# A change to a kernel

A Trainium2 kernel in raw Bass. Each change is traced through the code before it is run; then its result is given, and at the end why.

## The inputs

From the reference program:

~~~python
D_MODEL = 1024
BATCH = 1
SEQ = 1024
DEPTH = 1
D_MIX = D_MODEL
D_A = D_MIX // 2
D_B = D_MIX - D_A
CHUNK = 128
H_A = 4
HD_A = D_A // H_A
H_B = 4
HD_B = D_B // H_B
CONV_W = 31
D_FF = 4 * D_MODEL
IN_COLS = 2 * D_A + 2 * D_B
EPS = 1e-6
DEPTH_2 = 2
N_A_LAYERS = DEPTH_2 // 2
N_B_LAYERS = DEPTH_2 - N_A_LAYERS
QB = 128
DA_HEAD_DIM = 64
DA_HEADS = D_MODEL // (2 * DA_HEAD_DIM)
DA_QK = DA_HEADS * 2 * DA_HEAD_DIM
DA_V = DA_HEADS * 2 * DA_HEAD_DIM
DA_IN = 2 * DA_QK + DA_V + DA_V
LAMBDA_INIT = tuple(0.8 - 0.6 * math.exp(-0.3 * l) for l in range(N_A_LAYERS))
SB_HEAD_DIM = 64
SB_HEADS = D_MODEL // SB_HEAD_DIM
SB_W = SB_HEADS * SB_HEAD_DIM
SB_IN = SB_W + SB_W
ROPE_THETA = 500000.0
ROT_DIM = DA_HEAD_DIM // 4
RMS_EPS = 1e-6
_drawn_inputs = setup_inputs
def setup_inputs(seed=0):
    out = dict(first_inputs(seed))
    for name, value in second_inputs(seed + 1).items():
        if name != "x":
            out[name + "_2"] = value
    return out
def setup_inputs(seed=0):
    import zlib
    import numpy as np
    out = dict(_drawn_inputs(seed))
    spreads = {}
    factors = {'sgu_ln_g': 3.856,
     'sgu_ln_b': 8.0,
     'conv_ln_b': 4.939,
     'a_norm_2': 4.021,
     'a_q_norm_2': 8.0,
     'a_k_norm_2': 8.0,
     'a_lq1_2': 7.542,
     'a_lk1_2': 5.4,
     'a_lk2_2': 4.772,
     'a_subln_2': 6.245,
     'kv_norm_2': 7.005,
     'b_norm_2': 7.102}
    for name, (base, spread) in spreads.items():
        noise = np.random.default_rng([zlib.crc32(name.encode()), seed]).standard_normal(out[name].shape)
        drawn = base * np.exp(spread * noise) if base else spread * noise
        out[name] = __import__('jax').numpy.asarray(drawn.astype(out[name].dtype))
    for name, factor in factors.items():
        out[name] = (out[name] * factor).astype(out[name].dtype)
    return out
~~~

## The kernel

This version passes the check below. Parts that the changes do not touch are left out, as marked.

~~~python
import math
from contextlib import ExitStack
import concourse.bass as bass
from concourse import mybir
F32 = mybir.dt.float32
F16 = mybir.dt.float16
BF16 = mybir.dt.bfloat16
I32 = mybir.dt.int32
ALU = mybir.AluOpType
ACT = mybir.ActivationFunctionType
AX = mybir.AxisListType
P = 128
S = 1024
# ... lines 14 to 22 left out
ROWS = {"norm1": 0, "norm2": 8, "final_g": 16, "a_norm_2": 24, "kv_norm_2": 32, "b_norm_2": 40,
# ... lines 24 to 27 left out
NORM = {"norm1": 0, "norm2": 1, "a_norm_2": 3, "kv_norm_2": 4, "b_norm_2": 5}
# ... lines 29 to 31 left out
    def up(self, *key, by=1):
        self.n += by
        self.value[key] = self.n
        return self.sem, by
    def at(self, *key):
        return self.sem, self.value.get(key, 1)
# ... lines 38 to 40 left out
    def then_inc(self, sem, by):
        return self
# ... lines 43 to 45 left out
    def wait_ge(self, sem, value):
        if sem and self.passed.get(sem.name, 0) < value:
            self.passed[sem.name] = value
            if self.engine:
                self.engine.wait_ge(sem, value)
# ... lines 51 to 64 left out
    def tensor_tensor(self, *a):
        return self.engine.tensor_tensor(*a) if self.engine else Nothing()
# ... lines 67 to 89 left out
        self.turn, self.place, self.held, self.before, self.emptied = 0, {}, {}, {}, {}
# ... lines 91 to 104 left out
        up = signal.up(*mark)
# ... lines 106 to 120 left out
MEASURE, CONVERT = {}, {}
for _i in range(7, 38):
    if _i not in (28, 29):
        MEASURE[_i, 1], CONVERT[_i, 2] = _i + 2, _i + 2
for _i in (*range(7, 28), 30, 31, 32, 33, 35):
    del MEASURE[_i, 1], CONVERT[_i, 2]
for _j, _m, _c in ((7, None, (6, 7)), (8, (7, 2), (7, 3)), (9, (7, 7), (8, 1)),
# ... lines 128 to 135 left out
    if _m:
        MEASURE[_m] = _j
LOW = {(_i, _at + 1): _j for (_i, _at), _j in CONVERT.items() if (_i, _at) != (35, 8) and (_i, _at) != (30, 8)}
LOW[36, 1], LOW[31, 1] = 37, 32
SEVEN = range(9, 21, 2)
SECOND, SECOND_LOW = {(_i - 1, 7): _i for _i in SEVEN}, {(_i - 1, 8): _i for _i in SEVEN}
BOUNDED = (24, 25, 26, 27, 30)
def block_kernel(nc, A):
    ctx = ExitStack()
    with ctx:
# ... lines 146 to 148 left out
        def sig(name):
            if name not in signals:
                signals[name] = Signal(ctx.enter_context(nc.semaphore("s_" + name)))
            return signals[name]
        R0 = sb("R0", [P, 8192])
        R1 = sb("R1", [P, 8192])
        R2 = sb("R2", [P, 8192])
        R3 = sb("R3", [P, 4096 + 4 * (S + PAD)])
        RG = sb("RG", [P, 16384])
# ... lines 158 to 209 left out
        SUM = RG[:, 4096:5120].rearrange("p (k n) -> p k n", k=4)
# ... lines 211 to 215 left out
        def quarter(a, low, right):
            return a.rearrange("p (k n) -> p k n", k=8)[:, 4 * low:4 * low + 4, 256 * right:256 * right + 256]
        def seven_w(p, s):
            tile = seven_tile(s)
            return {1: quarter(tile, 0, 0), 2: quarter(tile, 1, 0), 3: seven_extra(s, 2), 4: quarter(tile, 1, 1),
                    5: seven_extra(s, 0), 6: seven_extra(s, 1), 7: quarter(tile, 0, 1)}[p]
# ... lines 222 to 229 left out
        def w_raw(i):
            return RG[:, 12288:16384] if i == 1 else RG[:, 0:4096]
# ... lines 232 to 249 left out
        def flat(name):
            a = A[{"norm1": "norm1_g", "norm2": "norm2_g"}.get(name, name)]
# ... lines 252 to 274 left out
        SQC = R0[:, 0:4096].rearrange("p (m n) -> p m n", m=4)
        tap_diagonals = R0[:, 4096:6144].rearrange("p (w q) -> p w q", w=16)
        gated_abs = R0[:, 6144:8192].bitcast(F16).rearrange("p (j n) -> p j n", j=8)
        gated_sums = mx[:, 16:24]
        MH = [a.bitcast(F16).rearrange("p (s k n) -> p s k n", s=2, k=4) for a in (R3[:, 0:4096], R2[:, 0:4096])]
        SQ3 = R3[:, 4096:8192].rearrange("p (k n) -> p k n", k=8)
        DGM = [OV[:, 512 * n:512 * n + 512].rearrange("p (t q) -> p t q", t=4) for n in range(2)]
        SQ2 = R2[:, 0:4096].rearrange("p (k n) -> p k n", k=8)
        SQ2n = R2[:, 4096:8192].rearrange("p (k n) -> p k n", k=8)
        FT = R2[:, 0:4096].rearrange("p (k n) -> p k n", k=4)
        FH = [R3[:, 4096 * i:4096 * i + 4096].bitcast(F16).rearrange("p (s k n) -> p s k n", s=2, k=4)
              for i in range(2)]
        SQF = [SQ2n, SQ1]
        raw_half = [SQ3, SQ2n]
        T1, T2, T3, T4 = SQ3[:, 0:4, :], SQ2n[:, 4:8, :], SQ2n[:, 0:4, :], SQ3[:, 4:8, :]
        T3H = OV[:, 0:2048].bitcast(F16).rearrange("p (s k n) -> p s k n", s=2, k=4)
        T1H = R2[:, 4096:6144].bitcast(F16).rearrange("p (s k n) -> p s k n", s=2, k=4)
        T4H = R2[:, 6144:8192].bitcast(F16).rearrange("p (s k n) -> p s k n", s=2, k=4)
        def seven_h(p, k, s):
            if p in (1, 2, 3):
                return h_rhs(k + (0, 4, 4)[p - 1], p // 3, s)
            if p == 6:
                return h_rhs(k, 1, s)
            return {4: T4H, 5: T1H, 7: T3H}[p][:, s, k, :]
        def sum_half(j, s):
            if j == 2:
                return HT[:, 4:8, 0, s, :, :].rearrange("p t k q -> p k t q")
            return {1: T1H, 3: T3H, 4: T4H}[j][:, s, :, :].rearrange("p k (t q) -> p k t q", t=4)
        def sum_raw(j):
            return {1: T1, 2: T2, 3: T3, 4: T4}[j].rearrange("p k (t q) -> p k t q", t=4)
        def squares_at(name, n, k, j=0):
            if name == "final":
                return SQF[n][:, j if k == 0 else 2 + 3 * j + (k - 1) % 3, :]
            if name == "norm2" and n == 0:
                return SQ3[:, k, :]
            return (SQ2, SQ2n)[n][:, k, :]
# ... lines 311 to 389 left out
        def tensor(e):
            full = sig("bank_full")
# ... lines 392 to 418 left out
            def bound(i):
                b = banks.take(("bound", i))
                e.wait_ge(*sig("w_peak").at(i))
                e.wait_ge(*banks.free(("bound", i)))
                e.matmul(b[:, 0:1], ones[:, :], w_col(i, 0), start=True, stop=True).then_inc(*full.up("bound", i))
            def feed(i, use):
                if CONVERT.get((i, use)) in BOUNDED:
                    bound(CONVERT[i, use])
            def h_ready(name, n):
                if name == "norm1":
                    return lambda k: sig("bank_dve").at("ht", n, k)
                return lambda k: sig("h_low").at(name, n, k)
# ... lines 431 to 630 left out
            for z, (n, c, mi) in enumerate(out_order):
                if z == 10:
                    sums("norm2", 0)
                if z == 11:
                    spread("norm2", 0)
                out_part(1, n, c, mi, range(3, 4) if z < 6 else range(4))
            def up(c):
                for z, (mi, n) in enumerate(half_first):
                    if c == 0 and z == 2:
                        spread("norm2", 1)
                    product_t(UP[c], mi, n, h_rhs, ("up", c, mi, n), ready=h_ready("norm2", n),
                              between=(lambda: sums("norm2", 1)) if (c, z) == (0, 1) else None)
            def up_seven(c):
                i = UP[c]
                for p in (1, 2, 6, 5, 7, 4, 3):
                    for m in range(2):
# ... lines 647 to 657 left out
                        if p in (5, 6, 7, 4):
                            e.wait_ge(*sig("t_low").at({5: 1, 6: 2, 7: 3, 4: 4}[p]))
# ... lines 660 to 867 left out
            for u in range(1, N + 2):
                if u == 1:
                    scores([3])
                elif 2 < u < N - 1:
                    if sb_groups[u + 1][0] < 4:
                        scores([u + 1])
                    elif u % 2:
# ... lines 875 to 931 left out
        def vector(e):
            full, step = sig("bank_full"), sig("dve_step")
            def measure(i):
                e.wait_ge(*sig("raw1" if i == 1 else "raw").at(i))
                e.tensor_reduce(w_col(i, 0), w_raw(i), AX.X, ALU.max,
                                apply_absolute_value=True).then_inc(*sig("w_peak").up(i))
# ... lines 938 to 942 left out
                e.tensor_scalar(inv.bitcast(I32), inv.bitcast(I32), EXPONENT, None,
                                ALU.bitwise_and).then_inc(*step.up())
                e.wait_ge(*step.last())
                return e.reciprocal(f, inv)
            def low_half(high, low, src, f):
                return e.scalar_tensor_tensor(low, src, f, high, ALU.mult, ALU.subtract)
            def seven_low(i, j):
                e.wait_ge(*sig("w_high").at(i, j))
                up = sig("weight").up(i) if j == 2 else sig("seven_low").up(i, j)
                if j == "tile":
                    low_half(seven_tile(0), seven_tile(1), w_raw(i), w_col(i, 2)).then_inc(*up)
# ... lines 954 to 959 stand in the diff
                    e.wait_ge(*full.at(*key))
                    power(w_inv(i), w_col(i, 2), banks.ap(key)[:, 0:1], key=key).then_inc(*sig("w_factor").up(i))
                    return
                e.wait_ge(*sig("w_top").at(i))
                power(w_inv(i), w_col(i, 2), w_col(i, 1), 12 if i in SEVEN else 14).then_inc(*sig("w_factor").up(i))
            def convert(i):
                factor(i)
                convert_low(i)
            def first_peak(j):
                e.wait_ge(*(sig("raw").at(0, 1) if j else sig("raw0").at(0, 0)))
                up = sig("w_peak").up(0) if j else step.up()
                e.tensor_reduce(w_col(0, j), w_raw(0)[:, 2048 * j:2048 * j + 2048], AX.X, ALU.max,
                                apply_absolute_value=True).then_inc(*up)
                if j == 0:
                    e.wait_ge(*step.last())
                    e.tensor_scalar(w_col(0, 0), w_col(0, 0), TINY, None, ALU.max).then_inc(*sig("w_peak").up(0, 0))
# ... lines 976 to 982 left out
                e.reciprocal(w_col(0, 2), w_inv(0)).then_inc(*sig("w_factor").up(0))
            def first_low(q):
                e.wait_ge(*sig("w_high").at(0, q))
                s, a = w_slot(0), 1024 * q
                low_half(s[:, a:a + 1024], s[:, 4096 + a:5120 + a], w_raw(0)[:, a:a + 1024], w_col(0, 2)).then_inc(
                    *(sig("weight").up(0) if q == 3 else sig("weight").up(0, q)))
            def convert_low(i):
                e.wait_ge(*sig("w_high").at(i))
                s = w_slot(i)
                low_half(s[:, 0:4096], s[:, 4096:8192], w_raw(i), w_col(i, 2)).then_inc(*sig("weight").up(i))
# ... lines 993 to 1005 stand in the diff
            def scale(i, inv, j=0):
                e.wait_ge(*sig("weight").at(i))
                e.tensor_tensor(w_scale(i, j), w_inv(i), inv, ALU.mult).then_inc(*sig("w_scale").up(i, j))
            def h_scale(i, norm):
                at = NORM[norm]
                scale(i, HINV[:, at:at + 1])
            def inverse(name, n):
                e.wait_ge(*sig("root").at(name, n))
                e.reciprocal(rs[:, 4 * n:4 * n + 4], st[:, 4 * n:4 * n + 4]).then_inc(*step.up())
            def diagonal(before, key, r):
# ... lines 1016 to 1021 left out
            def normalize(name, n, X, raw, ks=range(8)):
                e.wait_ge(*full.at("spread", name, n))
                b = banks.ap(("spread", name, n))
                for k in ks:
                    if name == "b_norm_2" and (k >= 4 or n):
                        e.wait_ge(*(sig("h_low").at(name, n, k - 4) if k >= 4 else sig("h_low").at(name, 0, k + 4)))
                    up = banks.empty([("spread", name, n)], sig("h_raw"), name, n, k) if k == 7 else sig("h_raw").up(name, n, k)
                    e.scalar_tensor_tensor(raw(k), X[:, k, cols512(n)], gain(name, k), b, ALU.mult, ALU.mult).then_inc(*up)
                    if k:
                        normalize_low(name, n, raw, k - 1)
                if k == 7:
                    normalize_low(name, n, raw, 7)
            def normalize_low(name, n, raw, k):
                e.wait_ge(*sig("h_high").at(name, n, k))
                e.tensor_tensor(HT[:, 4 * n:4 * n + 4, k // 4, 1, k % 4, :], tokens4(raw(k)), HT[:, 4 * n:4 * n + 4, k // 4, 0, k % 4, :],
                                ALU.subtract).then_inc(*sig("h_low").up(name, n, k))
            def residual(X, k, n, key, i, j=0):
# ... lines 1039 to 1041 left out
                e.scalar_tensor_tensor(x, banks.ap(key), w_scale(i, j), x, ALU.mult,
                                       ALU.add).then_inc(*banks.empty([key], sig("bank_dve"), *key))
            def bank_low(key, dst):
                e.wait_ge(*sig("bank_high").at(*key))
                e.scalar_tensor_tensor(dst, banks.ap(key), 2.0 ** -20, bank_high(key), ALU.mult,
                                       ALU.subtract).then_inc(*banks.empty([key], sig("bank_dve"), *key))
# ... lines 1048 to 1075 left out
            def tokens_low(n, k):
                key = ("ht", n, k)
                e.wait_ge(*sig("ht_high").at(n, k))
                e.scalar_tensor_tensor(HT[:, 4 * n:4 * n + 4, k // 4, 1, k % 4, :], tokens4(banks.ap(key)), gain("norm1", k),
                                       HT[:, 4 * n:4 * n + 4, k // 4, 0, k % 4, :], ALU.mult, ALU.subtract).then_inc(
# ... lines 1081 to 1111 left out
            def run_taps(k):
                for m, w in taps_order[taken[0]:taken[0] + k]:
                    first = turned_taps if m == 3 else 0
                    if w == first + 1:
                        e.wait_ge(*sig("glu").at(m, 1))
                        e.tensor_scalar(MIX[:, 4 + m, :], G[:, m, first:first + S], tap(first, m), gain("conv_b", m),
                                        ALU.mult, ALU.add).then_inc(*sig("conv_dve").up(m, first))
                    e.wait_ge(*sig("conv_dve").at(m, w - 1))
                    e.scalar_tensor_tensor(MIX[:, 4 + m, :], G[:, m, w:w + S], tap(w, m), MIX[:, 4 + m, :], ALU.mult,
                                           ALU.add).then_inc(*sig("conv_dve").up(m, w))
# ... lines 1122 to 1133 left out
            for j in range(3):
# ... lines 1135 to 1138 left out
                else:
                    e.scalar_tensor_tensor(bias_parts, bias_part, ident[0:3, j:j + 1], bias_parts, ALU.mult,
                                           ALU.add).then_inc(*step.up())
                if j < 2:
                    e.tensor_tensor(bias, bias, bias_part, ALU.subtract).then_inc(*step.up())
# ... lines 1144 to 1150 left out
            e.tensor_tensor(col(28), col(28), col(27), ALU.add).then_inc(*step.up())
# ... lines 1152 to 1183 left out
            e.tensor_tensor_reduce(LB0[:, 128:192], LB0[:, 128:192], LB0[:, 192:256], 1.0, 0.0, ALU.mult, ALU.add,
                                   lamt[:, 0:1])
            e.tensor_tensor_reduce(LB0[:, 256:320], LB0[:, 256:320], LB0[:, 320:384], 1.0, 0.0, ALU.mult, ALU.add,
                                   lamt[:, 1:2]).then_inc(*sig("lambda_sums").up())
            def attention_gains():
                e.wait_ge(*sig("lambda_exp").at())
                e.tensor_scalar(lamt[:, 4:5], lamt[:, 3:4], -LAM0, None, ALU.add).then_inc(*step.up())
                e.wait_ge(*step.last())
                e.tensor_tensor(lamt[:, 5:6], lamt[:, 4:5], lamt[:, 2:3], ALU.subtract).then_inc(*step.up())
# ... lines 1193 to 1217 left out
            for t in range(NT):
                e.wait_ge(*sig("v_stats").at(t))
                e.scalar_tensor_tensor(V[:, t, :], V[:, t, :], bna[:, t, 0:1], lng, ALU.subtract,
# ... lines 1221 to 1224 left out
            for t in range(NT):
                e.wait_ge(*sig("v_gain").at(t))
                e.wait_ge(*step.last())
                e.scalar_tensor_tensor(V[:, t, :], V[:, t, :], rs[:, 16 + t:17 + t], lnb, ALU.mult,
                                       ALU.add).then_inc(*sig("v_norm").up(t))
# ... lines 1230 to 1287 left out
            def out_residual(part, n, c, mi):
# ... lines 1289 to 1291 left out
                e.scalar_tensor_tensor(x, banks.ap(key), col(31 + c) if part else w_scale(4 + c), x, ALU.mult,
                                       ALU.add).then_inc(*banks.empty([key], sig("bank_dve"), *key))
# ... lines 1294 to 1325 left out
            for z, (n, c, mi) in enumerate(out_order):
                if mi == 0 and n == 0:
                    out_scale(1, c)
                if z == 10:
                    inverse("norm2", 0)
                    diagonal(None, ("norm2", 0), 0)
# ... lines 1332 to 1334 left out
                if 11 <= z < 15:
                    normalize("norm2", 0, XT, lambda k: SQ3[:, k, :], range(2 * z - 22, 2 * z - 20))
            def ff_square(c, z):
                mi, n = half_first[z]
                v = FT[:, mi, cols512(n)]
                e.wait_ge(*sig("bank_act").at("up", c, mi, n))
                e.tensor_tensor_reduce(v, v, v, 1.0, 0.0, ALU.mult, ALU.max,
                                       col(96 + 8 * (c % 2) + z)).then_inc(*sig("ff_square").up(c, z))
            def up(c):
                for z in range(8):
                    if c == 0 and z == 1:
                        inverse("norm2", 1)
                        diagonal(("norm2", 0), ("norm2", 1), 4)
# ... lines 1348 to 1355 stand in the diff
                        ff_square(c, y)
                e.wait_ge(*sig("ff_square").last())
                e.tensor_reduce(col(112 + c % 2), col(96 + 8 * (c % 2), 8), AX.X,
                                ALU.max).then_inc(*sig("ff_peak").up(c))
            def up_sum(c, p, m):
                mi, n = {2: (m, 0), 5: (2 + m, 1), 4: (2 + m, 0), 3: (m, 1)}[p]
                held = FT[:, mi, cols512(n)] if p != 5 else FT[:, mi, cols512(0)]
                key = ("up", c, 5, m) if p == 3 else ("up", c, p, m)
                e.wait_ge(*full.at("up", c, p, m))
                e.wait_ge(*sig("up_copy").at(c, {2: 1, 5: 7, 4: 7, 3: 6}[p], m))
                up = sig("up_sum").up(c, p, m) if p == 5 else banks.empty([key], sig("up_sum"), c, p, m)
                e.tensor_tensor(FT[:, mi, cols512(n)], banks.ap(key), held, ALU.add).then_inc(*up)
# ... lines 1368 to 1374 left out
            def up_seven(c):
                for g in range(14):
                    feed(UP[c], g + 1)
                    if g == 0:
                        h_scale(UP[c], "norm2")
# ... lines 1380 to 1382 left out
                        up_square(c, 2, g - 4)
                    if g in (8, 9):
                        up_sum(c, 5, g - 8)
                    if g in (10, 11):
                        up_sum(c, 4, g - 10)
                        up_square(c, 5, g - 10)
                    if g in (12, 13):
                        up_sum(c, 3, g - 12)
                        up_square(c, 4, g - 12)
                up_square(c, 3, 0)
                up_square(c, 3, 1)
# ... lines 1394 to 1399 stand in the diff
            def split_f(c):
                e.wait_ge(*sig("ff_top").at(c))
                power(col(59 + c % 2), col(114 + c % 2), col(121 + c % 2)).then_inc(*sig("ff_factor").up(c))
                for n in range(2):
                    e.wait_ge(*sig("f_high").at(c, n))
                    low_half(FH[c % 2][:, 0, :, cols512(n)], FH[c % 2][:, 1, :, cols512(n)], FT[:, :, cols512(n)],
                             col(114 + c % 2)).then_inc(*sig("f_low").up(c, n))
            def down(key, use):
                _, c, mi, n = key
                feed(DOWN[c], use)
                if use == 1:
# ... lines 1411 to 1428 left out
                e.wait_ge(*full.at("spread", "final_g", n))
                b = banks.ap(("spread", "final_g", n))
                for k in ks:
                    x = XT[:, k, cols512(n)]
                    up_ = banks.empty([("spread", "final_g", n)], sig("final_x"), n, k) if k == 7 else sig("final_x").up(n, k)
                    e.scalar_tensor_tensor(tokens4(x), tokens4(x), gain("final_g", k), tokens4(b), ALU.mult,
                                           ALU.mult).then_inc(*up_)
            up(0)
            split_f(0)
            up(1)
            e.wait_ge(*full.at("spread", "norm2", 1))
# ... lines 1440 to 1447 stand in the diff
                up_seven(c)
            for j, key in enumerate(ff_end[0]):
                if j == 3:
                    split_f(7)
                down(key, j + 1)
            for j, key in enumerate(ff_end[1]):
                down(key, j + 1)
            for j, key in enumerate(ff_end[2]):
                if j == 6:
                    final_factors(0)
                    diagonal(("norm2", 1), ("a_norm_2", 0), 8)
# ... lines 1459 to 1462 left out
            def qk_norm(u):
# ... lines 1464 to 1471 left out
                e.tensor_reduce(oss[:, 0:8], g3(sqb), AX.X, ALU.add).then_inc(*sig("qk_sum").up(u))
# ... lines 1473 to 1484 left out
            def qk_low(u):
                key = ("qt", u)
                e.wait_ge(*sig("qk_high").at(u))
                e.tensor_tensor(qk_dst(u, 1), banks.ap(key).rearrange("p (h q) -> p h q", h=4), qk_dst(u, 0),
                                ALU.subtract).then_inc(*banks.empty([key], sig("bank_dve"), *key))
# ... lines 1490 to 1519 left out
            for t in range(NT):
                if t == 0:
                    h_scale(28, "a_norm_2")
                    h_scale(29, "a_norm_2")
                    measure(30)
# ... lines 1525 to 1541 left out
            def finish_mean(bt4):
# ... lines 1543 to 1547 left out
                e.scalar_tensor_tensor(m, l1, EPS * P, m, ALU.mult, ALU.add).then_inc(*sig("o_mean").up(bt4))
# ... lines 1549 to 1579 left out
            for u in range(N + 4):
                if u < da_first:
                    top(u, (0, 1))
                elif u < N:
                    top(u, (0,))
                    top(u, (1,))
                if 1 <= u < N + 1:
# ... lines 1587 to 1597 left out
                    for x in range(n):
                        ax = a[:, w * x:w * x + w]
                        join = e.scalar_tensor_tensor(ax, a2[:, w * x:w * x + w], ro[:, x:x + 1], ax, ALU.mult, ALU.add)
                    join.then_inc(*sig("joined_a").up(v))
                if 3 <= u < N + 3 and da_groups[u - 3][1][-1] % 4 == 3:
# ... lines 1603 to 1611 left out
                    e.tensor_reduce(oss2[:, c0:c0 + 4], sqb.rearrange("p (h e) -> p h e", h=4), AX.X,
                                    ALU.add).then_inc(*sig("o_sum").up(i, g))
                if da_first <= u < da_first + 8:
                    j = u - da_first
                    e.wait_ge(*sig("raw").at(31))
                    e.tensor_reduce(col(112 + j), w_raw(31)[:, 512 * j:512 * j + 512], AX.X, ALU.max,
                                    apply_absolute_value=True).then_inc(*step.up())
                if u == da_first + 8:
                    e.wait_ge(*step.last())
                    e.tensor_reduce(w_col(31, 0), col(112, 8), AX.X, ALU.max).then_inc(*sig("w_peak").up(31))
# ... lines 1622 to 1663 left out
            for c in range(2):
                for z, (mi, n) in enumerate(half_first if c == 0 else tile_first):
# ... lines 1666 to 1668 left out
                    if c == 0 and z in (2, 3):
                        normalize("kv_norm_2", 1, X3, lambda k: SQ2n[:, k, :], range(4 * z - 8, 4 * z - 4))
# ... lines 1671 to 1699 left out
            measure(40)
# ... lines 1701 to 1724 left out
            for u in range(N + 3):
# ... lines 1726 to 1751 left out
                if u - 1 in sb_pieces:
                    s = w_slot(40)
                    e.wait_ge(*sig("w_high").at(40, u - 1))
                    low_half(piece(s, u - 1), piece(s[:, 4096:8192], u - 1), piece(w_raw(40), u - 1), w_col(40, 2)).then_inc(
# ... lines 1756 to 1759 left out
            for c in range(2):
                for t in range(NT):
# ... lines 1762 to 1770 left out
                    if (t, c) == (NT - 1, 1):
                        for x in range(2):
# ... lines 1773 to 1775 left out
                            e.scalar_tensor_tensor(h, banks.ap(key)[:, 0:256], cc, h, ALU.mult,
                                                   ALU.add).then_inc(*banks.empty([key], sig("bank_dve"), *key))
                    else:
                        e.wait_ge(*full.at("fo", t, c))
                        e.scalar_tensor_tensor(o, banks.ap(("fo", t, c)), cc, o, ALU.mult, ALU.add).then_inc(
                            *banks.empty([("fo", t, c)], sig("bank_dve"), "fo", t, c))
                    if (c, t) == (0, 1):
                        measure(41)
                    if (c, t) == (0, 3):
                        convert(41)
        def scalar(e):
            full = sig("bank_full")
            def convert(i):
# ... lines 1789 to 1798 left out
                e.activation(w_slot(i)[:, 0:4096], w_raw(i), ACT.Copy, scale=w_col(i, 2)).then_inc(*sig("w_high").up(i))
            def seven_high(i):
                e.wait_ge(*sig("w_factor").at(i))
                e.wait_ge(*full.at(*last_product.get(before_slot(i), ())))
                e.wait_ge(*sig("w_added").at(i, 0))
                e.activation(seven_extra(0, 0), SUM, ACT.Copy, scale=w_col(i, 2)).then_inc(*sig("w_high").up(i, 0))
                e.wait_ge(*sig("w_added").at(i, "tile"))
                e.activation(seven_tile(0), w_raw(i), ACT.Copy, scale=w_col(i, 2)).then_inc(*sig("w_high").up(i, "tile"))
            def seven_second(i):
                e.wait_ge(*sig("w_added").at(i, 1))
                e.activation(seven_extra(0, 1), SUM, ACT.Copy, scale=w_col(i, 2)).then_inc(*sig("w_high").up(i, 1))
                e.wait_ge(*sig("w_added").at(i, 2))
                e.activation(seven_extra(0, 2), quarter(w_raw(i), 1, 0), ACT.Copy, scale=w_col(i, 2)).then_inc(
                    *sig("w_high").up(i, 2))
            def feed(i, use):
                if (i, use) in CONVERT and CONVERT[i, use] in SEVEN:
                    seven_high(CONVERT[i, use])
                elif (i, use) in CONVERT:
                    convert(CONVERT[i, use])
                if (i, use) in SECOND:
                    seven_second(SECOND[i, use])
# ... lines 1820 to 1832 left out
            def normalize(name, n, raw, ks=range(8), ready=None):
                if ready:
                    e.wait_ge(*ready)
                for k in ks:
                    e.wait_ge(*sig("h_raw").at(name, n, k))
                    e.copy(HT[:, 4 * n:4 * n + 4, k // 4, 0, k % 4, :], tokens4(raw(k))).then_inc(*sig("h_high").up(name, n, k))
# ... lines 1839 to 1842 left out
            def total(i):
                e.wait_ge(*sig("raw1" if i == 1 else "raw").at(i))
# ... lines 1845 to 1851 left out
                e.activation(out, w_raw(i), ACT.Abs, accum_out=w_col(i, 0)).then_inc(*sig("w_sum").up(i))
# ... lines 1853 to 1882 left out
            def first_high(q):
                e.wait_ge(*sig("w_factor").at(0))
                a = 1024 * q
                e.activation(w_slot(0)[:, a:a + 1024], w_raw(0)[:, a:a + 1024], ACT.Copy, scale=w_col(0, 2)).then_inc(
# ... lines 1887 to 2004 left out
            for z, (n, c, mi) in enumerate(out_order):
                if z == 10:
                    root("norm2", 0)
                square("norm2", n, 4 * c + mi, XT, sig("bank_dve").at("out", 1, n, c, mi))
                if 11 <= z < 15:
                    normalize("norm2", 0, lambda k: SQ3[:, k, :], range(2 * z - 22, 2 * z - 20))
            def ff_relu(c, z):
# ... lines 2012 to 2017 left out
                else:
                    e.wait_ge(*sig("h_low").at("norm2", 0, 7))
                e.activation(FT[:, mi, cols512(n)], banks.ap(key), ACT.Relu, scale=w_scale(UP[c])).then_inc(
                    *banks.empty([key], sig("bank_act"), *key))
            def up(c):
                for z in range(8):
                    if c == 0 and z == 1:
                        root("norm2", 1)
                    if c == 0 and z in (2, 3):
                        normalize("norm2", 1, lambda k: SQ2n[:, k, :], range(4 * z - 8, 4 * z - 4))
                    feed(UP[c], z + 1)
                    for y in range(z + 1) if c == 0 and z == 3 else [z] if c or z > 3 else []:
# ... lines 2030 to 2037 stand in the diff
                e.wait_ge(*sig("f_low").at(c - 1, 1))
                up = banks.empty([("up", c, 1, m)], sig("up_copy"), c, p, m) if p == 7 else sig("up_copy").up(c, p, m)
                e.copy(FT[:, mi, cols512(n)], banks.ap(("up", c, 1, m))).then_inc(*up)
            def up_relu(c, p):
                mi, n = {2: (0, 0), 5: (2, 1), 4: (2, 0), 3: (0, 1)}[p]
                v = FT[:, mi:mi + 2, cols512(n)]
                e.wait_ge(*sig("up_sum").at(c, p, 1))
                if p == 5:
                    e.wait_ge(*sig("up_sum").at(c, p, 1))
                e.wait_ge(*sig("w_scale").at(UP[c], 0))
# ... lines 2048 to 2059 left out
                    if g == 10:
                        up_relu(c, 5)
                    if g == 12:
                        up_relu(c, 4)
                up_relu(c, 3)
            def sum_high(j):
                if j == 3:
                    e.wait_ge(*full.at("spread", "mix", 1, 3))
                    e.wait_ge(*sig("v_norm").at(NT - 1))
                    e.wait_ge(*full.at("sgu", 3, 1))
                if j == 1:
                    e.wait_ge(*sig("t_low").at(3))
# ... lines 2072 to 2084 stand in the diff
                                 scale=col(114 + c % 2)).then_inc(*sig("f_high").up(c, n))
            def final_roots(n):
                c = 4 * n
                e.wait_ge(*full.at("sums", "final", n))
                e.activation(st[:, c:c + 4], banks.ap(("sums", "final", n))[:, 0:4], ACT.Sqrt, bias=epst[:, 0:1],
                             scale=1.0 / D).then_inc(*sig("final_root").up(n))
                e.wait_ge(*sig("bank_dve").at("final", n))
                e.activation(st[:, 8 + c:12 + c], st[:, 16 + c:20 + c], ACT.Sqrt, bias=epst[:, 0:1],
                             scale=1.0 / D).then_inc(*sig("final_root2").up(n))
            def final_h(n, ks):
                normalize("a_norm_2", n, lambda k: SQF[n][:, k, :], ks, full.at("up", 7, 3, 1))
            up(0)
            split_f(0)
# ... lines 2098 to 2105 stand in the diff
                up_seven(c)
            for j, key in enumerate(ff_end[0]):
                if j == 2:
                    split_f(7)
                feed(DOWN[6], j + 1)
            e.wait_ge(*sig("final_gains").at())
            for j, key in enumerate(ff_end[1]):
                feed(DOWN[7], j + 1)
                square("final", 0, j, XT, sig("bank_dve").at(*key))
            for j, key in enumerate(ff_end[2]):
                if j == 6:
# ... lines 2117 to 2136 left out
            def qk_high(u):
                e.wait_ge(*full.at("qt", u))
                which, c, t = qk_units[u]
                if which:
                    e.wait_ge(*sig("h_low").at("a_norm_2", 1, 7))
# ... lines 2142 to 2265 left out
            for c in range(2):
                for z, (mi, n) in enumerate(half_first if c == 0 else tile_first):
                    if c == 0 and z == 1:
                        root("kv_norm_2", 1)
                    if c == 0 and z in (2, 3):
                        normalize("kv_norm_2", 1, lambda k: SQ2n[:, k, :], range(4 * z - 8, 4 * z - 4),
# ... lines 2272 to 2276 left out
            for t in range(NT):
                for c in range(2):
                    feed(34 + c, t + 1)
                    if (t, c) == (0, 0):
                        e.wait_ge(*sig("h_low").at("kv_norm_2", 1, 7))
# ... lines 2282 to 2297 left out
            e.wait_ge(*sig("h_low").at("b_norm_2", 1, 7))
# ... lines 2299 to 2329 left out
            for u in range(N + 4):
# ... lines 2331 to 2365 left out
                if u in sb_pieces:
                    e.wait_ge(*sig("w_factor").at(40))
                    e.wait_ge(*full.at(*last_product.get(39, ())))
                    e.activation(piece(w_slot(40), u), piece(w_raw(40), u), ACT.Copy, scale=w_col(40, 2)).then_inc(
# ... lines 2370 to 2378 left out
                    e.copy(OUT[t][:, cols512(c)], banks.ap(key)).then_inc(*banks.empty([key], sig("bank_act"), *key))
                    if (c, t) == (0, 3):
                        convert(41)
        def gpsimd(e):
            def across(top, peak):
                return e.partition_all_reduce(top, peak, P, bass.bass_isa.ReduceOp.max)
            def measure(i):
                if i in BOUNDED:
                    return
                e.wait_ge(*sig("w_peak").at(i))
                across(w_col(i, 1), w_col(i, 0)).then_inc(*sig("w_top").up(i))
# ... lines 2390 to 2447 stand in the diff
                    if k > 1:
                        e.wait_ge(*sig("square_sum_0" if j == 0 and name == "final" else "square_sum").at(name, n, k - 1))
                    if k:
                        acc = squares_at(name, n, 0, j)
                        e.tensor_tensor(acc, acc, squares_at(name, n, k, j), ALU.add).then_inc(
                            *sig("square_sum_0" if j == 0 and name == "final" else "square_sum").up(name, n, k))
            e.wait_ge(*sig("gain_peak").at())
            across(scl[:, 12:18], scl[:, 6:12]).then_inc(*sig("gain_top").up("norms"))
            across(scl[:, 26:28], scl[:, 24:26]).then_inc(*sig("gain_top").up("conv"))
            e.wait_ge(*sig("w_peak").at(0))
            across(col(78, 2), col(72, 2)).then_inc(*sig("w_top").up(0))
            for i in range(1, 6):
                total(i)
            e.wait_ge(*sig("gated_peak").at())
            across(col(90), col(86)).then_inc(*sig("gated_top").up())
            total(6)
            for n in range(2):
                for k in range(8):
                    add_square("norm2", n, k)
            total(7)
            def up(c):
                for z in range(8 if c < 2 else 14):
# ... lines 2470 to 2480 stand in the diff
                    feed(DOWN[c - 2], j + 1)
                up(c)
            for j, key in enumerate(ff_end[0]):
                feed(DOWN[6], j + 1)
            for j, key in enumerate(ff_end[1]):
                feed(DOWN[7], j + 1)
                add_square("final", 0, j)
            for j, key in enumerate(ff_end[2]):
                feed(DOWN[key[1]], j % 8 + 9)
                if j >= 8:
                    add_square("final", 1, j - 8)
            g3 = lambda a: a.rearrange("p (g d) -> p g d", g=8)
            for u, (which, c, t) in enumerate(qk_units):
# ... lines 2494 to 2504 left out
                e.tensor_tensor(r3(1)[:, :, 8:16], g3(q)[:, :, 0:8], sn, ALU.mult).then_inc(*sig("pool_step").up())
                e.wait_ge(*sig("pool_step").last())
                e.tensor_tensor(g3(q)[:, :, 0:16], r3(0), r3(1), ALU.add).then_inc(*sig("rotated").up(u))
# ... lines 2508 to 2523 left out
            measure(31)
# ... lines 2525 to 2539 left out
            measure(40)
# ... lines 2541 to 2543 left out
            measure(41)
        def sync(e):
            def load(i):
                name = "raw1" if i == 1 else "raw"
                if i > 1:
                    e.wait_ge(*sig("weight").at(0 if i == 2 else i - 1))
                if i == 31:
                    e.wait_ge(*sig("bank_full").at("ta", 3, 0))
                    e.wait_ge(*sig("joined_a").at(2))
                e.dma_start(w_raw(i).rearrange("p (k n) -> p k n", k=4 if w_wide(i) else 8),
                            w_source(i)).then_inc(*sig(name).up(i, by=16))
            for t in range(NT):
                if t == 4:
                    for j in range(2):
                        e.dma_start(w_raw(0)[:, 2048 * j:2048 * j + 2048].rearrange("p (k n) -> p k n", k=4),
                                    w_source(0)[:, 4 * j:4 * j + 4, :]).then_inc(
                            *(sig("raw").up(0, 1, by=16) if j else sig("raw0").up(0, 0, by=16)))
# ... lines 2561 to 2577 left out
            e.wait_ge(*sig("bank_full").at("za", len(da_groups) - 1, 1))
# ... lines 2579 to 2582 left out
            e.wait_ge(*sig("bank_full").at("zb", len(sb_groups) - 1))
# ... lines 2584 to 2660 left out
~~~

## The check

Each version is built for the chip and then run in the instruction-level simulator with its race detector on. The run must end, and the outputs must be finite and agree with the reference within bounds. A version can fail by a data race, a semaphore race, a deadlock, NaN or inf, wrong values, a read of memory that it has not written, or a refusal by the build. The simulator fills memory that was never written with NaN and refuses most reads of bytes that still belong to an earlier tile. The race detector takes semaphore waits and drains, with what follows from them, as order. Queue order serves between TensorE's matmuls and transposes, except in the row-tile case below; on another engine it does not order a compute instruction's write after an earlier compute instruction's read, whatever the distance. It also counts as data races, when nothing orders them, two engines on one PSUM bank and 32-partition quadrant, reads included; two matmuls from different row tiles of one tiling mode into one bank and quadrant; and two Pool instructions in which different Q7 cores both read or both write the same 16 partitions, the cores being counted from each operand's start partition. A wait on an engine's compute instruction covers its earlier compute instructions. Most reads of SBUF or PSUM bytes last written under another tensor's name are refused, padding included.

## Change 1, to the kernel above

~~~diff
--- before.py
+++ after.py
@@ -954,6 +954,25 @@
                 else:
                     src = quarter(w_raw(i), 1, 0) if j == 2 else SUM
                     low_half(seven_extra(0, j), seven_extra(1, j), src, w_col(i, 2)).then_inc(*up)
+            def first_sum(i):
+                e.wait_ge(*sig("raw").at(i))
+                if i == 9:
+                    e.wait_ge(*full.at("up", 0, 3, 1))
+                e.tensor_tensor(SUM, quarter(w_raw(i), 0, 1), quarter(w_raw(i), 1, 1), ALU.add).then_inc(
+                    *sig("w_added").up(i, 0))
+            def third_sum(i):
+                e.wait_ge(*sig("w_peak").at(i))
+                e.wait_ge(*sig("w_added").at(i, 0))
+                a21 = quarter(w_raw(i), 0, 1)
+                e.tensor_tensor(a21, quarter(w_raw(i), 0, 0), a21, ALU.subtract).then_inc(*sig("w_added").up(i, "tile"))
+            def second_sum(i):
+                e.wait_ge(*sig("seven_low").at(i, 0))
+                e.tensor_tensor(SUM, SUM, quarter(w_raw(i), 0, 0), ALU.subtract).then_inc(*sig("w_added").up(i, 1))
+            def fourth_sum(i):
+                e.wait_ge(*sig("seven_low").at(i, "tile"))
+                e.wait_ge(*sig("w_added").at(i, 1))
+                a12 = quarter(w_raw(i), 1, 0)
+                e.tensor_tensor(a12, a12, SUM, ALU.subtract).then_inc(*sig("w_added").up(i, 2))
             def factor(i):
                 if i in BOUNDED:
                     key = ("bound", i)
@@ -993,13 +1012,19 @@
             def feed(i, use):
                 if (i, use) in LOW and LOW[i, use] in SEVEN:
                     seven_low(LOW[i, use], 0)
+                    second_sum(LOW[i, use])
                     seven_low(LOW[i, use], "tile")
+                    fourth_sum(LOW[i, use])
                 elif (i, use) in LOW:
                     convert_low(LOW[i, use])
                 if (i, use) in SECOND_LOW:
                     seven_low(SECOND_LOW[i, use], 1)
                     seven_low(SECOND_LOW[i, use], 2)
-                if (i, use) in MEASURE:
+                if (i, use) in MEASURE and MEASURE[i, use] in SEVEN:
+                    first_sum(MEASURE[i, use])
+                    measure(MEASURE[i, use])
+                    third_sum(MEASURE[i, use])
+                elif (i, use) in MEASURE:
                     measure(MEASURE[i, use])
                 if (i, use) in CONVERT:
                     factor(CONVERT[i, use])
@@ -1348,8 +1373,12 @@
                     if c == 0 and z in (2, 3):
                         normalize("norm2", 1, XT, lambda k: SQ2n[:, k, :], range(4 * z - 8, 4 * z - 4))
                     feed(UP[c], z + 1)
-                    if c == 1 and z in (4, 5):
-                        sum_low((3, 1)[z - 4])
+                    if c == 0 and z > 4:
+                        token_sum((1, 3, 2)[z - 5])
+                    if c == 1 and z == 1:
+                        token_sum(4)
+                    if c == 1 and z in (1, 2, 4):
+                        sum_low({1: 3, 2: 1, 4: 4}[z])
                     if z == 0:
                         h_scale(UP[c], "norm2")
                     for y in range(z + 1) if c == 0 and z == 3 else [z] if c or z > 3 else []:
@@ -1394,6 +1423,16 @@
                 e.wait_ge(*sig("ff_square").last())
                 e.tensor_reduce(col(112 + c % 2), col(96 + 8 * (c % 2), 8), AX.X,
                                 ALU.max).then_inc(*sig("ff_peak").up(c))
+            def token_sum(j):
+                out, a, b = {1: (T1, T3, T1), 3: (T3, T2, T3), 2: (T2, T2, T1), 4: (T4, T4, T2)}[j]
+                if j in (2, 3):
+                    e.wait_ge(*sig("t_added").at(1))
+                if j == 2:
+                    e.wait_ge(*sig("t_added").at(3))
+                if j == 4:
+                    e.wait_ge(*sig("t_added").at(2))
+                e.wait_ge(*sig("h_low").at("norm2", 1, 7))
+                e.tensor_tensor(out, a, b, ALU.subtract).then_inc(*sig("t_added").up(j))
             def sum_low(j):
                 e.wait_ge(*sig("t_high").at(j))
                 e.tensor_tensor(sum_half(j, 1), sum_raw(j), sum_half(j, 0), ALU.subtract).then_inc(*sig("t_low").up(j))
@@ -1440,8 +1479,8 @@
             e.tensor_tensor(cols[:, 24:32], cols[:, 24:32], cols[:, 16:24], ALU.mult).then_inc(*sig("final_gains").up())
             for c in range(2, 8):
                 for j, key in enumerate(ff_middle[c]):
-                    if c == 2 and j in (3, 4):
-                        sum_low(2 * j - 4)
+                    if c == 2 and j == 1:
+                        sum_low(2)
                     if j == (6 if c == 2 else 3):
                         split_f(c - 1)
                     down(key, j + 1)
@@ -2030,8 +2069,8 @@
                         ff_relu(c, y)
                     if c == 0 and z == 4:
                         total(7)
-                    if c == 1 and z in (3, 4):
-                        sum_high((3, 1)[z - 3])
+                    if c == 1 and z in (0, 1, 3):
+                        sum_high({0: 3, 1: 1, 3: 4}[z])
             def up_copy(c, p, m):
                 mi, n = {1: (m, 0), 6: (m, 1), 7: (2 + m, 0)}[p]
                 e.wait_ge(*full.at("up", c, p, m))
@@ -2072,13 +2111,14 @@
                 if j == 2:
                     e.wait_ge(*full.at("up", 1, 3, 1))
                 if j == 4:
-                    e.wait_ge(*sig("t_low").at(2))
+                    e.wait_ge(*sig("t_low").at(1))
+                    e.wait_ge(*sig("t_added").at(2))
                 e.wait_ge(*sig("t_added").at(j))
                 e.copy(sum_half(j, 0), sum_raw(j)).then_inc(*sig("t_high").up(j))
             def split_f(c):
                 e.wait_ge(*sig("ff_factor").at(c))
                 if c == 1:
-                    e.wait_ge(*sig("t_low").at(4))
+                    e.wait_ge(*sig("t_low").at(2))
                 e.wait_ge(*(full.at("down", c - 2, 7, 1) if c > 1 else full.at("out", 1, 1, 1, 3)))
                 for n in range(2):
                     e.activation(FH[c % 2][:, 0, :, cols512(n)], FT[:, :, cols512(n)], ACT.Copy,
@@ -2098,8 +2138,8 @@
             up(1)
             for c in range(2, 8):
                 for j, key in enumerate(ff_middle[c]):
-                    if c == 2 and j in (1, 3):
-                        sum_high(j + 1)
+                    if c == 2 and j == 0:
+                        sum_high(2)
                     if j == (5 if c == 2 else 2):
                         split_f(c - 1)
                     feed(DOWN[c - 2], j + 1)
@@ -2390,58 +2430,9 @@
             def total(i):
                 e.wait_ge(*sig("w_sum").at(i))
                 across(w_col(i, 1), w_col(i, 0)).then_inc(*sig("w_top").up(i))
-            def first_sum(i):
-                e.wait_ge(*sig("raw").at(i))
-                if i == 9:
-                    e.wait_ge(*sig("bank_full").at("up", 0, 3, 1))
-                raw = w_raw(i)
-                for x in range(0, 4, 2):
-                    up = sig("w_added").up(i, 0) if x else sig("pool_step").up()
-                    e.tensor_tensor(SUM[:, x:x + 2, :], quarter(raw, 0, 1)[:, x:x + 2, :],
-                                    quarter(raw, 1, 1)[:, x:x + 2, :], ALU.add).then_inc(*up)
-            def third_sum(i):
-                e.wait_ge(*sig("w_peak").at(i))
-                e.wait_ge(*sig("w_added").at(i, 0))
-                raw = w_raw(i)
-                for x in range(0, 4, 2):
-                    up = sig("w_added").up(i, "tile") if x else sig("pool_step").up()
-                    a21 = quarter(raw, 0, 1)[:, x:x + 2, :]
-                    e.tensor_tensor(a21, quarter(raw, 0, 0)[:, x:x + 2, :], a21, ALU.subtract).then_inc(*up)
-            def second_sums(i):
-                e.wait_ge(*sig("seven_low").at(i, 0))
-                raw = w_raw(i)
-                for x in range(0, 4, 2):
-                    up = sig("w_added").up(i, 1) if x else sig("pool_step").up()
-                    e.tensor_tensor(SUM[:, x:x + 2, :], SUM[:, x:x + 2, :], quarter(raw, 0, 0)[:, x:x + 2, :],
-                                    ALU.subtract).then_inc(*up)
-                e.wait_ge(*sig("seven_low").at(i, "tile"))
-                e.wait_ge(*sig("w_added").at(i, 1))
-                for x in range(0, 4, 2):
-                    up = sig("w_added").up(i, 2) if x else sig("pool_step").up()
-                    a12 = quarter(raw, 1, 0)[:, x:x + 2, :]
-                    e.tensor_tensor(a12, a12, SUM[:, x:x + 2, :], ALU.subtract).then_inc(*up)
-            def token_sum(j):
-                out, a, b = {1: (T1, T3, T1), 3: (T3, T2, T3), 2: (T2, T2, T1), 4: (T4, T4, T2)}[j]
-                if j == 2:
-                    e.wait_ge(*sig("t_added").at(1))
-                    e.wait_ge(*sig("t_added").at(3))
-                if j == 4:
-                    e.wait_ge(*sig("t_added").at(2))
-                if j == 3:
-                    e.wait_ge(*sig("t_added").at(1))
-                e.wait_ge(*sig("h_low").at("norm2", 1, 7))
-                for k in range(4):
-                    up = sig("t_added").up(j) if k == 3 else sig("pool_step").up()
-                    e.tensor_tensor(out[:, k, :], a[:, k, :], b[:, k, :], ALU.subtract).then_inc(*up)
             def feed(i, use):
-                if (i, use) in MEASURE and MEASURE[i, use] in SEVEN:
-                    first_sum(MEASURE[i, use])
                 if (i, use) in MEASURE:
                     measure(MEASURE[i, use])
-                if (i, use) in MEASURE and MEASURE[i, use] in SEVEN:
-                    third_sum(MEASURE[i, use])
-                if (i, use) in SECOND:
-                    second_sums(SECOND[i, use])
             def add_square(name, n, k):
                 for j in range(2 if name == "final" else 1):
                     e.wait_ge(*sig("square").at(name, n, k, j))
@@ -2470,11 +2461,7 @@
                     feed(UP[c], z + 1)
                 e.wait_ge(*sig("ff_peak").at(c))
                 across(col(121 + c % 2), col(112 + c % 2)).then_inc(*sig("ff_top").up(c))
-            token_sum(1)
-            token_sum(3)
-            token_sum(2)
             up(0)
-            token_sum(4)
             up(1)
             for c in range(2, 8):
                 for j, key in enumerate(ff_middle[c]):
~~~

### Trace

1. Hunks in order.
 - Vector gains `first_sum`, `third_sum`, `second_sum`, `fourth_sum`, on SUM (RG 4096:5120) and quarters of `w_raw(i)`; semaphore `w_added`.
 - Vector `feed` calls them around `seven_low` and `measure`.
 - Vector `up`: token sums 1, 3, 2 at c=0, z=5, 6, 7; sum 4 at c=1, z=1; `sum_low` 3, 1, 4 at c=1, z=1, 2, 4.
 - Vector gains `token_sum` (T1..T4, `t_added`).
 - Vector c=2 loop: only `sum_low(2)`, at j=1.
 - Scalar `up(1)`: `sum_high` 3, 1, 4 at z=0, 1, 3.
 - Scalar `sum_high(4)` waits `t_low(1)` and `t_added(2)` instead of `t_low(2)`; `split_f(1)` waits `t_low(2)` instead of `t_low(4)`.
 - Scalar c=2 loop: only `sum_high(2)`, at j=0.
 - Pool loses all of these sums and their calls.

2. Weight sums, first trip i=9. `MEASURE` is at (7,7), so this is `up(1)`, z=6. `first_sum(9)` waits `raw` and `full.at("up", 0, 3, 1)`; `full` is `sig("bank_full")`, the same semaphore Pool used. The tensor's up(0) product is long issued by then, so no cycle arises. `measure` then reads the raw tile, and `third_sum` overwrites quarter (0,1). Could that write pass the two earlier reads on Vector? No: `e.wait_ge(*sig("w_peak").at(i))` covers the reduction and `w_added.at(i, 0)` covers `first_sum`. Pool's `measure` reads only `w_col(i, 0)`.

3. At `feed(8,2)`, LOW gives 9. `seven_low(9,0)` waits `w_high(9,0)`, so Scalar has finished reading SUM. `second_sum` waits `seven_low(9,0)`, then rewrites SUM. `seven_low(9,"tile")` waits `w_high(9,"tile")`; Scalar reaches that after `w_added(9,"tile")`, issued on Vector back at (7,7). `fourth_sum` waits `seven_low(i, "tile")` and `w_added(i, 1)` before writing quarter (1,0). Scalar's `seven_second` at (8,7) reads SUM and that quarter behind `w_added` 1 and 2. There is no cycle: the Vector work at use 2 needs Scalar only up to use 1.

4. Middle and last trips, i=13 and i=19. Does `first_sum(i)` overwrite SUM while `seven_low(i-2,1)` still reads it? `raw(i)` was loaded after `weight(i-1)`, and `load(i-1)` after `weight(i-2)`, whose increment is `seven_low(i-2,2)` on Vector, later than the read of SUM. The `raw` wait closes it. `w_added` now has one incrementing engine, in order 0, tile, 1, 2 per weight, so its values are monotone. Operands are float32 SBUF tiles starting at partition 0, which Vector can take.

5. Token sums. `token_sum(1)` at z=5 waits `h_low("norm2", 1, 7)`, incremented at z=3 of the same loop by `normalize`; that is ahead in program order. Each raw column's Scalar reader is behind `h_high`, which `normalize_low` waited on. Sum 3 writes T3 after sum 1 read it, by `t_added(1)`; sum 2 waits 1 and 3; sum 4 waits 2. The values are 1, 2, 3, 4 for j=1, 3, 2, 4.

6. Now the fp16 halves. In float32 columns: T1 is R3 4096:6144, T4 is R3 6144:8192. `SQ2n = R2[:, 4096:8192]` has eight rows of 512, so T3 (rows 0:4) is R2 4096:6144 and T2 (rows 4:8) is R2 6144:8192. `T1H = R2[:, 4096:6144]` lies over T3, and `T4H = R2[:, 6144:8192]` lies over T2. `T3H` is in OV.

7. Order 3, 1, 4, 2. `sum_high(3)` reads T3; `sum_low(3)` reads it too and raises `t_low(3)`. `sum_high(1)` writes over T3 behind `e.wait_ge(*sig("t_low").at(3))`: closed. `sum_high(4)` writes T4H over T2. Who still reads T2? `token_sum(4)` does, closed by `t_added(4)`. `sum_high(2)` and `sum_low(2)` do as well, through `sum_raw(2)`, which is T2, and they now come later, at c=2, j=0 and j=1. The old `t_low(2)` wait guarded exactly this. The new `t_low(1)` and `t_added(2)` say only that T1 was consumed and that T2 was produced. So T2 is overwritten before its halves are taken.

8. What does that give in the detector? Vector's `sum_low(4)`, in `up(1)` at z=4, writes `sum_half(4, 1)`, the second half of T4H, R2 7168:8192. Scalar's `sum_high(2)` reads R2 6144:8192. Its waits are `full.at("up", 1, 3, 1)`, a tensor increment, and `t_added(2)`, which Vector raised in `up(0)` at z=7, long before `sum_low(4)`. Neither covers `sum_low(4)`.

9. Could Scalar have met something later from Vector in between? In `up(1)`, z=4..7, the printed lines give it `feed(7, z+1)` and `ff_relu`. The feeds of 8 and 9 are at (7,3) and (8,1). Part of `ff_relu` is left out (lines 2012 to 2017); the printed branch waits `h_low`, an old value. Could the tensor chain carry it? `up(1)` banks are emptied by `bank_act` from Scalar, and the printed tensor `up` waits on h and weights, not on `t_low` or `ff_square`. The first visible Scalar wait beyond `sum_low(4)` is `t_low(2)` in `split_f(1)`, at j=5, after the read. The write and the read stand unordered on what is printed.

10. Scalar's own pair is suspect as well: `sum_high(4)` writes R2 6144:7168 and `sum_high(2)` reads it with no wait on `t_high(4)`. The Trainium skill's VectorE page measures a same-engine read after write going stale without a semaphore, including a ScalarE accumulator output used as the next op's scale.

11. Data consequence, should no race be raised: `sum_high(2)` interprets pairs of fp16 words as float32. The result would be nonsense, often huge, and fp16 copies of it into HT could be inf. Every later `up_seven` part that uses that HT block is spoiled.

12. Remaining places. `split_f(1)` overwrites R3 4096:8192, holding T1 and T4; `t_low(2)` is Vector's fourth `t_low`, after 3, 1 and 4, so it covers them. `sum_high(2)` writes HT behind the last up(1) product. Pool's `up` keeps its waits, and nothing in the printed Pool code waits on `t_added`.

13. Weighing: the clobbering of T2 by T4H holds on every schedule. It is met first as an unordered access, Vector's `sum_low(4)` write against Scalar's `sum_high(2)` read of the same R2 bytes, which the detector should see whatever the timing. Inf or wrong values would only follow from it. The forecast is a data race, with inf or NaN next, then wrong values if a left-out wait happens to order the pair.

Verdict before the run: it fails with a data race (chance of passing: 4 in 100).

### Result

The version failed with a data race.

~~~text
RaceCondition: Single-core race (core 0)
READ(R2) without proper synchronization with prior op WRITE(R2) which is Activation instruction #210, but this READ is only synchronized with Activation instructions through #206.
Prior Instruction I-605 : ACT TensorCopy wait:S[s_t_added]>=4 out=[dt.float16@R2_set+12288:[[16384, 128], [1, 2048]]] in=[dt.float32@R3_set+6144:[[8312, 128], [1, 2048]]]  update:S[s_t_high]++1
Current Instruction I-614 : ACT TensorCopy out=[dt.float16@R0_set+8192:[[16384, 128], [128, 4], [2048, 4], [1, 128]]] in=[dt.float32@R2_set+6144:[[8192, 128], [1, 2048]]]  update:S[s_t_high]++1
~~~

## Trying a fix

Steps 7 and 10 found this fault. The write, Activation #210 (I-605), is `sum_high(4)` filling T4H at R2 6144:7168. The read I-614, ordered only through #206, is `sum_high(2)` taking T2 there. Sum 4 must follow `t_low(2)`; sum 2 cannot move earlier, as HT is busy.

~~~diff
--- before.py
+++ after.py
@@ -1378,6 +1378,6 @@
                     if c == 1 and z == 1:
                         token_sum(4)
-                    if c == 1 and z in (1, 2, 4):
-                        sum_low({1: 3, 2: 1, 4: 4}[z])
+                    if c == 1 and z in (1, 2):
+                        sum_low({1: 3, 2: 1}[z])
                     if z == 0:
                         h_scale(UP[c], "norm2")
@@ -1480,6 +1480,6 @@
             for c in range(2, 8):
                 for j, key in enumerate(ff_middle[c]):
-                    if c == 2 and j == 1:
-                        sum_low(2)
+                    if c == 2 and j in (1, 3):
+                        sum_low(j + 1)
                     if j == (6 if c == 2 else 3):
                         split_f(c - 1)
@@ -2070,6 +2070,6 @@
                     if c == 0 and z == 4:
                         total(7)
-                    if c == 1 and z in (0, 1, 3):
-                        sum_high({0: 3, 1: 1, 3: 4}[z])
+                    if c == 1 and z in (0, 1):
+                        sum_high({0: 3, 1: 1}[z])
             def up_copy(c, p, m):
                 mi, n = {1: (m, 0), 6: (m, 1), 7: (2 + m, 0)}[p]
@@ -2112,6 +2112,5 @@
                     e.wait_ge(*full.at("up", 1, 3, 1))
                 if j == 4:
-                    e.wait_ge(*sig("t_low").at(1))
-                    e.wait_ge(*sig("t_added").at(2))
+                    e.wait_ge(*sig("t_low").at(2))
                 e.wait_ge(*sig("t_added").at(j))
                 e.copy(sum_half(j, 0), sum_raw(j)).then_inc(*sig("t_high").up(j))
@@ -2119,5 +2118,5 @@
                 e.wait_ge(*sig("ff_factor").at(c))
                 if c == 1:
-                    e.wait_ge(*sig("t_low").at(2))
+                    e.wait_ge(*sig("t_low").at(4))
                 e.wait_ge(*(full.at("down", c - 2, 7, 1) if c > 1 else full.at("out", 1, 1, 1, 3)))
                 for n in range(2):
@@ -2139,6 +2138,6 @@
             for c in range(2, 8):
                 for j, key in enumerate(ff_middle[c]):
-                    if c == 2 and j == 0:
-                        sum_high(2)
+                    if c == 2 and j in (0, 2):
+                        sum_high(j + 2)
                     if j == (5 if c == 2 else 2):
                         split_f(c - 1)
~~~

The order becomes 3, 1, 2, 4. `t_low(2)` follows both reads of T2, and `split_f(1)` again waits for the last sum, `t_low(4)`. Scalar takes sums 2 and 4 at j=0 and 2, Vector at j=1 and 3, so each wait looks back and no cycle appears. The sums stay on Vector. The remaining risk is a race, hidden by this one, in the weight sums or in a left-out user of OV or SUM; the printed waits cover those, so a pass is likely. Chance of passing: 85 in 100.

The patched version passed the check.

The pass confirms that the fault is cured: T2 is converted before T4's halves cover it. The token and weight sums stay on Vector, and sums 3 and 1 keep their earlier turns. The patch gives up the early conversion of sum 4, whose halves go back to the c=2 loop. No hunk was tested alone, so none is proven needed, and the patched version was not run on a chip. The printed waits cannot speak for users of OV or SUM in left-out lines; for those only the run speaks.

## Why change 1 failed

The check's statement gives the deciding rule: outside TensorE the race detector takes order from semaphore waits and drains, with what follows from them. Before the change `sum_high(4)` waited `t_low(2)`. Vector raises that in `sum_low(2)`, which itself waits `t_high(2)`, so both reads of T2 were over before the write. A chip would be harmed: even in perfect program order the failing version converts float16 bits as float32 T2.

The trace in hindsight. Step 7 decided it, and step 10 named the exact pair that the message reports, with the right columns. Step 13 is false in "It is met first as an unordered access, Vector's `sum_low(4)` write against Scalar's `sum_high(2)` read": the message names two Activation instructions. The Vector pair of step 8 is not named, and step 9 leaned on left-out lines of `ff_relu`. Step 9 is also false in "The first visible Scalar wait beyond `sum_low(4)` is `t_low(2)` in `split_f(1)`": with the feed of 9 at (8,1), `seven_high(9)` waits `w_factor(9)` earlier, and `split_f(1)` itself waits `ff_factor(1)` before `t_low(2)`. All of these come after the read, so the step's conclusion stands. In the patched version `sum_high(4)` and `sum_low(4)` come after both reads of T2, so neither overlap remains. No run reached the inf or wrong values of step 11.

To carry over. When a change reorders conversions whose outputs lie over other sources, check for each write that every remaining reader of those bytes now comes earlier. Where writer and reader share a queue other than TensorE's, look for a semaphore wait or a drain that orders them as well.
